# A change to a kernel

A Trainium2 kernel in raw Bass. Each change is traced through the code before it is run; then its result is given, and at the end why.

## The inputs

From the reference program:

~~~python
D_MODEL = 1024
BATCH = 1
SEQ = 512
DEPTH = 1
C_CONV = 512
CONV_WIDTH = 31
RW_HEADS = 8
RW_HEAD_DIM = 64
RW_WIDTH = RW_HEADS * RW_HEAD_DIM
LORA_W = 32
LORA_A = 32
LORA_G = 96
N_BRANCH = 2
PK_HEADS = 8
PK_DIM = 256
PK_HALF = PK_DIM // 2
N_KEYS = 128
N_EXPERTS = N_KEYS * N_KEYS
PK_TOPK = 16
EXPERT_BLOCK = 128
NORM_EPS = 1e-6
LN_EPS = 1e-5
GN_EPS = 64e-5
COL_CONV = 2 * C_CONV
COL_RKV = 3 * RW_WIDTH
COL_LORA = LORA_W + LORA_A + LORA_G
COL_GATE = N_BRANCH * D_MODEL
D_IN = COL_CONV + COL_RKV + COL_LORA + COL_GATE
kernel_name = 'hybrid_conv_rwkv7_peer_block'
_drawn_inputs = setup_inputs
def setup_inputs(seed: int = 0) -> dict:
    key = jax.random.key(seed)
    ks = jax.random.split(key, 40)
    f32 = jnp.float32
    L = DEPTH
    def nrm(k, shape, std):
        return jax.random.normal(k, shape, f32) * std
    def ones_noise(k, shape, base=1.0):
        return base + 0.05 * jax.random.normal(k, shape, f32)
    return {
        'x': jax.random.normal(ks[0], (BATCH, SEQ, D_MODEL), f32),
        'norm_mix_g': ones_noise(ks[1], (L, D_MODEL)),
        'w_in': nrm(ks[2], (L, D_MODEL, D_IN), D_MODEL ** -0.5),
        'conv_dw': nrm(ks[3], (L, CONV_WIDTH, C_CONV), CONV_WIDTH ** -0.5),
        'conv_dw_b': nrm(ks[4], (L, C_CONV), 0.02),
        'conv_ln_g': ones_noise(ks[5], (L, C_CONV)),
        'conv_ln_b': nrm(ks[6], (L, C_CONV), 0.02),
        'conv_pw': nrm(ks[7], (L, C_CONV, D_MODEL), C_CONV ** -0.5),
        'conv_pw_b': nrm(ks[8], (L, D_MODEL), 0.02),
        'rw_mu': jax.random.uniform(ks[9], (L, COL_RKV + COL_LORA), f32),
        'rw_w0': jax.random.uniform(ks[10], (L, RW_WIDTH), f32, -5.0, -1.0),
        'rw_w2': nrm(ks[11], (L, LORA_W, RW_WIDTH), 0.3 * LORA_W ** -0.5),
        'rw_a0': nrm(ks[12], (L, RW_WIDTH), 0.1),
        'rw_a2': nrm(ks[13], (L, LORA_A, RW_WIDTH), LORA_A ** -0.5),
        'rw_g2': nrm(ks[14], (L, LORA_G, RW_WIDTH), LORA_G ** -0.5),
        'rw_k_k': ones_noise(ks[15], (L, RW_WIDTH), 0.85),
        'rw_k_a': ones_noise(ks[16], (L, RW_WIDTH)),
        'rw_r_k': nrm(ks[17], (L, RW_HEADS, RW_HEAD_DIM), 0.1),
        'rw_gn_g': ones_noise(ks[18], (L, RW_WIDTH)),
        'rw_gn_b': nrm(ks[19], (L, RW_WIDTH), 0.02),
        'rw_w_o': nrm(ks[20], (L, RW_WIDTH, D_MODEL), RW_WIDTH ** -0.5),
        'w_out': nrm(ks[21], (L, D_MODEL, D_MODEL), D_MODEL ** -0.5),
        'norm_ffn_g': ones_noise(ks[22], (L, D_MODEL)),
        'peer_wq': nrm(ks[23], (L, D_MODEL, PK_HEADS * PK_DIM), D_MODEL ** -0.5),
        'peer_keys': nrm(ks[24], (L, PK_HEADS, 2, N_KEYS, PK_HALF), PK_HALF ** -0.5),
        'peer_u': nrm(ks[25], (L, N_EXPERTS, D_MODEL), D_MODEL ** -0.5),
        'peer_v': nrm(ks[26], (L, N_EXPERTS, D_MODEL), 0.25),
        'norm_f_g': ones_noise(ks[27], (D_MODEL,)),
    }
def setup_inputs(seed=0):
    import zlib
    import numpy as np
    out = dict(_drawn_inputs(seed))
    spreads = {}
    factors = {'conv_dw_b': 3.136,
     'conv_ln_b': 4.842,
     'conv_pw_b': 3.677,
     'rw_w2': 5.589,
     'rw_a0': 3.529,
     'rw_k_k': 12.095,
     'rw_gn_g': 3.119,
     'rw_gn_b': 15.329,
     'conv_ln_g': 3.101,
     'norm_ffn_g': 3.207}
    for name, (base, spread) in spreads.items():
        noise = np.random.default_rng([zlib.crc32(name.encode()), seed]).standard_normal(out[name].shape)
        drawn = base * np.exp(spread * noise) if base else spread * noise
        out[name] = __import__('jax').numpy.asarray(drawn.astype(out[name].dtype))
    for name, factor in factors.items():
        out[name] = (out[name] * factor).astype(out[name].dtype)
    return out
~~~

## The kernel

This version passes the check below. Parts that the changes do not touch are left out, as marked.

~~~python
from contextlib import ExitStack
import numpy as np
import concourse.bass as bass
from concourse import mybir
F32 = mybir.dt.float32
F32R = mybir.dt.float32r
U32 = mybir.dt.uint32
U16 = mybir.dt.uint16
ALU = mybir.AluOpType
ACT = mybir.ActivationFunctionType
AX = mybir.AxisListType
P = 128
D, T = 1024, 512
DC = D // P
CB = 512 // P
TAPS = 31
HEADS, HD = 8, 64
CHUNK = 64
TT = T // P
LW, LA, LG = 32, 32, 96
PKH, TOPK, NK = 8, 16, 128
NORM_EPS, LN_EPS, GN_EPS = 1e-6, 1e-5, 64e-5
C_ID, C_M1024, C_M512, C_HEAD1, C_CENTER, C_IOTA = range(6)
# ... lines 24 to 41 left out
PRE = 2
NG = NK // G
DT = TT - 1
TD = DT * P
T_W = 32
NTB = TD // T_W
WI = TD // (2 * T_W)
NPRE = PRE * NG
PRE_W = 4 * WI
PRE_T = NPRE - PRE_W
SR = 8
# ... lines 53 to 56 left out
def build(nc, xT, consts, smalls, sels, reset, vecs, wlora, wall, w2a2, g2, keysT, uT, u_tab, v_tab, gfrow,
          w_dram, g_dram, gate_dram, y):
    def at(name, kb, shape, dt=F32):
        return nc.alloc_sbuf_tensor_at(name, shape, dt, offset=16512 + int(kb * KB))
# ... lines 61 to 78 left out
    cdev = at("cdev", 80.875, [P, TT])
# ... lines 80 to 85 left out
    hH = at("hH", 93, [P, DC, T], F32R)
    hL = at("hL", 109, [P, DC, T], F32R)
# ... lines 88 to 90 left out
    wloH = at("wloH", 130.25, [P, DC, LW + LA + LG], F32R)
    wloL = at("wloL", 135.5, [P, DC, LW + LA + LG], F32R)
    sq = at("sq", 191, [P, DC, T])
    root4 = at("root4", 80.90625, [P, TT])
# ... lines 95 to 138 left out
    h2H = at("h2H", 93, [P, DC, T], F32R)
    h2L = at("h2L", 109, [P, DC, T], F32R)
# ... lines 141 to 147 left out
    h2f = at("h2f", 173, [P, DC, T])
# ... lines 149 to 161 left out
    et = at("et", 76, [P, 3, TD])
# ... lines 163 to 167 left out
    uH = at("uH", 28, [P, 2, DC, P], F32R)
    uL = at("uL", 36, [P, 2, DC, P], F32R)
    vraw = at("vraw", 44, [P, G, D])
    vH = at("vH", 60, [P, G, D], F32R)
    vL = at("vL", 76, [P, G, D], F32R)
    ge = at("ge", 183, [P, 2, TD])
    aH = at("aH", 125, [P, G, TD], F32R)
    aL = at("aL", 131, [P, G, TD], F32R)
    gl = at("gl", 137, [P, 2, PRE, TD])
    af = at("af", 3, [P, 2, TD])
    wg = at("wg", 157, [P, 2, NTB, G, T_W])
# ... lines 179 to 185 stand in the diff
    spa = at("spa", 186.375, [P, SR])
    ssq = at("ssq", 186.5, [P, TT])
    rtok = at("rtok", 11.5, [P, TT])
    rsf = at("rsf", 186.5625, [P, TT])
    gfb = at("gfb", 36, [P, D])
    yo = at("yo", 12, [P, TT, D])
    sqj = at("sqj", 28, [P, D])
    def C(i):
        return cst[:, i, :]
    def vc(name, i=0, n=1, rows=P):
        o = VOFF[name] + i
        return vec[0:rows, o:o + n]
    def bc1(a, n):
        return a.unsqueeze(2).broadcast_to([P, a.shape[1], n, a.shape[2]])
    def bc2(a, n):
        return a.unsqueeze(3).broadcast_to([P, a.shape[1], a.shape[2], n])
    def bc(col, n):
        return col.unsqueeze(2).broadcast_to([P, col.shape[1], n])
    def small(i):
        return sml[:, i, :].unsqueeze(1).unsqueeze(1).broadcast_to([P, 2, CB, HD])
# ... lines 206 to 209 left out
    def half(q):
        return slice(HD * q, HD * q + HD)
    def tile(t):
        return slice(t * P, (t + 1) * P)
# ... lines 214 to 234 left out
    with ExitStack() as ctx:
        def sem(name):
            return ctx.enter_context(nc.semaphore(name))
        units = [ctx.enter_context(nc.psum_tensor(f"unit{i}", [P, 2, 512], F32)) for i in range(4)]
        bank = [units[i // 2][:, i % 2, :] for i in range(8)]
        filled = [sem(f"bank{i}_filled") for i in range(8)]
        taken = [sem(f"bank{i}_taken") for i in range(8)]
# ... lines 242 to 252 left out
        h_new, h_high, h_split = sem("h_new"), sem("h_high"), sem("h_split")
# ... lines 254 to 271 left out
        best_sub, best_exp, oh2_ready, batch_begun = (sem(n) for n in [
            "best_sub", "best_exp", "oh2_ready", "batch_begun"])
        g_stored = [sem(f"g{i}_stored") for i in range(2)]
        ee_picked, ee_ready = sem("ee_picked"), sem("ee_ready")
        rh_ready, wmm_done, wst_ready = sem("rh_ready"), sem("wmm_done"), sem("wst_ready")
        wst_stored = [sem(f"wst{i}_stored") for i in range(2)]
        u_loaded = [sem(f"u{i}_loaded") for i in range(G)]
        v_loaded = [sem(f"v{i}_loaded") for i in range(G)]
        wg_loaded = [sem(f"wg{i}_loaded") for i in range(2)]
        uh_ready, ul_ready, scores_done, gelu_ready = (sem(n) for n in [
            "uh_ready", "ul_ready", "scores_done", "gelu_ready"])
        act_ready, ah_ready, al_ready = sem("act_ready"), sem("ah_ready"), sem("al_ready")
# ... lines 284 to 290 stand in the diff
        y_ready, y_stored = sem("y_ready"), sem("y_stored")
        block = ctx.enter_context(nc.Block())
        acc = [units[0], units[1], units[3]]
        def parts(t):
            return [slice(0, 512), slice(512, D)] if t == DT - 1 else [slice(0, D)]
        def wait_low(eng, q, g):
            mine = [x for x in range(G) if (x in POOL_V) == (g in POOL_V)]
            eng.wait_ge(vl_pool if g in POOL_V else vl_dve, len(mine) * q + mine.index(g) + 1)
        def wait_filled(eng, name):
            eng.wait_ge(filled[turn[name][0]], turn[name][1])
        def wait_taken(eng, name):
# ... lines 302 to 306 left out
        def ps(name):
            return bank[turn[name][0]]
# ... lines 309 to 311 left out
        def _(pe):
            def begin(name, b):
# ... lines 314 to 318 left out
                return bank[b]
# ... lines 320 to 334 left out
            def mm(out, lhsT, rhs, start=True, stop=True):
                return pe.matmul(out, lhsT, rhs, start=start, stop=stop, skip_group_check=True)
            def mm3(out, lH, lL, rH, rL, first, last):
                mm(out, lH, rH, first, False)
                mm(out, lH, rL, False, False)
                return mm(out, lL, rH, False, last)
            def high_then_low(o, n, xH, xL, k0, k1, parts=None):
                for k in range(k0, k1):
# ... lines 343 to 351 left out
                    last = mm(o[:, :], w[:, n % WSPL, c, :], x[:, c, :], k == 0, k == 3 * DC - 1)
# ... lines 353 to 356 left out
            def mean_square(name, b, total, nth):
                o = begin(name, b)
                pe.wait_ge(sum_grown, (nth + 1) * DC)
                mm(o[:, :], C(C_M1024), total[:, :]).then_inc(filled[b], 1)
            def piece(n, k0, k1):
                o = begin(f"w{n}", 6 + n % 2) if k0 == 0 else bank[6 + n % 2]
                last = high_then_low(o, n, hH, hL, k0, k1)
                if k1 == 3 * DC:
                    last.then_inc(fill_sem(f"w{n}"), 1)
            def first_half(n):
                piece(n, 0, 12)
            def second_half(n):
                piece(n, 12, 3 * DC)
# ... lines 370 to 372 left out
            def idle(count, n):
                for _ in range(count):
                    mm(bank[7][:, 0:n], zeros[:, 0:P], zeros[:, 0:n])
            pe.wait_ge(idle_ready, 1)
            idle(9, T)
            pe.wait_ge(s_first, 32)
            o = begin("ms1", 0)
            pe.wait_ge(sum_grown, DC)
            for t in range(TT):
                last = mm(o[:, t:t + 1], rs[:, tile(t)], C(C_M1024)[:, 0:1], t == 0, t == TT - 1)
            last.then_inc(fill_sem("ms1"), 1)
# ... lines 384 to 399 stand in the diff
            def among(n, k0, k1, small):
                for k in range(k0, k1):
                    piece(n, k, k + 1)
                    if small:
                        small.pop(0)()
                assert not small
            def key_norms(n, k0, k1):
                u = begin_unit("knorm")
                pe.wait_ge(kk_squared, CB)
                def one(t, i):
                    last = mm(u[:, 0, t * HEADS:(t + 1) * HEADS], sqk[:, i, tile(t)], sel[:, i, :],
# ... lines 411 to 414 left out
            def to_channels(o, col):
                for i in range(CB):
                    for q in range(2):
                        hd = q * CB + i
                        last = mm(o[half(q), i * P:(i + 1) * P], col[:, hd:hd + 1].broadcast_to([P, HD]), C(C_ID))
                return last
            def low_rank(t):
                u = begin_unit(f"zw{t}", f"za{t}")
                for i in range(CB):
                    cols = slice(i * P, (i + 1) * P)
                    last_w = mm(u[:, 0, cols], w2a2_s[0:LW, cols], lwa[0:LW, tile(t)])
                    last_a = mm(u[:, 1, cols], w2a2_s[LW:LW + LA, cols], lwa[LW:LW + LA, tile(t)])
                last_w.then_inc(fill_sem(f"zw{t}"), 1)
                last_a.then_inc(fill_sem(f"za{t}"), 1)
# ... lines 429 to 432 left out
            def products(t, which):
# ... lines 434 to 438 left out
                for k, (name, l, r) in enumerate(names):
                    for i in range(CB):
                        cols = slice(256 * k + HD * i, 256 * k + HD * i + HD)
                        for q, p in ((0, 0), (1, 1), (0, 1), (1, 0)):
                            last = mm(u[half(p), q, cols], f[l][half(q), i, half(p)], f[r][half(q), i, half(p)])
                    last.then_inc(fill_sem(f"{name}{t}"), 1)
                if which == 2:
                    for k in range(2):
                        last = mm(u[:, k, 256:512], C(C_HEAD1), pk[:, 2 * k:2 * k + 2, :])
                    last.then_inc(fill_sem(f"rk{t}"), 1)
            def token_major(t):
                pe.wait_ge(feats_ready, t + 1)
                for parts in ((("nktT", nkt), ("vT", v_in[:, :, tile(t)])), (("beT", be), ("keT", ke))):
                    u = begin_unit(*[f"{name}{t}" for name, _ in parts])
                    for k, (name, src) in enumerate(parts):
                        for i in range(CB):
                            last = pe.transpose(u[:, k, i * P:(i + 1) * P], src[:, i, :], C(C_ID))
                        last.then_inc(fill_sem(f"{name}{t}"), 1)
            def by_head(o, l, r, n=HD):
                for hd in range(HEADS):
                    for p in range(2):
                        last = mm(o[half(p), hd * n:(hd + 1) * n], l[half(p), hd, :], r[half(p), hd, :])
# ... lines 461 to 467 left out
            def blocks_of(u, k, hp, to, l, l_at, r, r_at):
                i, o, s = to[hp]
                assert l_at[hp][1] == r_at[hp][1] == i
                cols = slice(256 * k + HD * (s % 4), 256 * k + HD * (s % 4) + HD)
                return mm(u[half(o), s // 4, cols], l[half(i), l_at[hp][2], :], r[half(i), r_at[hp][2], :])
# ... lines 473 to 516 left out
            def solved(t):
# ... lines 518 to 521 left out
                for k in range(2):
                    for hd in range(4):
                        for p in range(2):
                            last = mm(u[half(p), k, hd * P:(hd + 1) * P],
# ... lines 526 to 528 left out
            def transfer(t):
# ... lines 530 to 534 left out
                for i in range(CB):
                    for p, q in ((0, 0), (1, 1), (0, 1), (1, 0)):
                        hd = q * CB + i
                        last = mm(u[half(q), p, i * P:(i + 1) * P], ws[s][half(p), hd, 0:HD], bm[s][half(p), hd, :])
                last.then_inc(fill_sem(f"at{t}"), 2)
            def inputs(t, n, k0, k1):
# ... lines 541 to 544 left out
                for i in range(CB):
                    if i == CB // 2:
                        piece(n, k0, k1)
                    for f in range(4):
                        for p, q in ((0, 0), (1, 1), (0, 1), (1, 0)):
# ... lines 550 to 555 left out
                            last = mm(o, l, r, i == 0 and f == 0, i == CB - 1 and f == 3)
# ... lines 557 to 563 left out
            def chain(c):
# ... lines 565 to 568 left out
                for i in range(CB):
                    for q in range(2):
                        last = mm(u[half(q), 0, i * HD:(i + 1) * HD], trans[t % 2][half(q), p, i, :], s_[half(q), i, :])
                last.then_inc(fill_sem(f"CH{c}"), 1)
            def state_out(t):
                u = begin_unit(f"SR{t}")
                wait_taken(pe, f"rt{t}")
                for p in range(2):
# ... lines 577 to 579 left out
                    for i in range(CB):
                        for q in range(2):
                            o = i * P + p * CHUNK
                            last = mm(u[half(q), 0, o:o + CHUNK], s_[half(q), i, :],
                                      r_in[half(q), i, t * P + p * CHUNK:t * P + (p + 1) * CHUNK])
                last.then_inc(fill_sem(f"SR{t}"), 1)
            def centre(t):
                u = begin_unit(f"gc{t}")
                wait_taken(pe, f"SR{t}")
                mm(u[:, 0, :], C(C_CENTER), yt[:, :, tile(t)]).then_inc(fill_sem(f"gc{t}"), 1)
            def group_square(t):
                u = begin_unit(f"gv{t}")
                pe.wait_ge(ysq_ready, t + 1)
                for i in range(CB):
                    last = mm(u[:, 0, 0:HEADS], gsq[:, i, :], sel[:, i, :], i == 0, i == CB - 1)
                last.then_inc(fill_sem(f"gv{t}"), 1)
            def group_back(t):
                u = begin_unit(f"gr{t}", f"gg{t}")
                for i in range(CB):
                    last = mm(u[:, 1, i * P:(i + 1) * P], g2_s[:, i * P:(i + 1) * P], lgs[:, tile(t)])
# ... lines 600 to 602 left out
            def conv_mean():
                u = begin_unit("cmean")
                pe.wait_ge(conv_out, CB)
                for i in range(CB):
                    last = mm(u[:, 0, :], C(C_M512), cy[:, i, :], i == 0, i == CB - 1)
                last.then_inc(fill_sem("cmean"), 1)
            def conv_square(n, k0, k1):
                u = begin_unit("cvar")
                def one(t, i):
                    pe.wait_ge(cy_sq, i + 1)
                    last = mm(u[:, 0, t:t + 1], csq[:, i, tile(t)], C(C_M512)[:, 0:1],
                              t == 0 and i == 0, t == TT - 1 and i == CB - 1)
                    if (t, i) == (TT - 1, CB - 1):
                        last.then_inc(fill_sem("cvar"), 1)
                among(n, k0, k1, [lambda t=t, i=i: one(t, i) for i in range(CB) for t in range(TT)])
            def conv_back():
# ... lines 619 to 625 stand in the diff
                    units_free()
                    pe.wait_ge(s_small, 32)
                    key_norms(n, 0, 3 * DC)
                    continue
                elif n == 6:
                    pe.wait_ge(lora_ready, 2)
                    low_rank(0)
                elif n == 7:
                    norm_back(0)
                whole(n)
            products(0, 0)
            products(0, 1)
            piece(12, 0, 6)
            products(0, 2)
            piece(12, 6, 12)
            low_rank(1)
            second_half(12)
# ... lines 643 to 650 stand in the diff
            piece(14, 21, 24)
            token_major(1)
            masked_value(0, 1)
            def level(lv, n, a, b, beside=()):
                level_x(lv, a, b)
                first_half(n)
                level_n(lv, a, b)
                for step, t in beside:
                    step(t)
                second_half(n)
            level(0, 15, 0, 1, [(low_rank, 2)])
# ... lines 662 to 670 left out
            piece(20, 15, 18)
# ... lines 672 to 674 left out
            piece(20, 21, 24)
# ... lines 676 to 704 left out
            piece(30, 15, 18)
# ... lines 706 to 708 left out
            piece(30, 21, 24)
            piece(31, 0, 3)
            chain(5)
            state_out(2)
            piece(31, 3, 12)
# ... lines 714 to 716 left out
            piece(31, 12, 24)
# ... lines 718 to 721 left out
            piece(32, 16, 24)
# ... lines 723 to 731 left out
            for d in range(DC):
                n = W_P + d
                pe.wait_ge(wh_ready, n + 1)
                for name, b, c0, xH, xL, ready, per in ((f"pw{d}", 2 * (d % 2), 0, cyH, cyL, cy_ready, 1),
                                                        (f"wo{d}", 2 * (d % 2) + 1, CB, oH, oL, o_ready, 0)):
                    o = begin(name, b)
                    for c in range(CB):
                        if d == 0:
                            pe.wait_ge(ready, c + 1 if per else TT)
                        mm(o[:, :], wH[:, n % WSPL, c0 + c, :], xH[:, c, :], c == 0, False)
                        mm(o[:, :], wH[:, n % WSPL, c0 + c, :], xL[:, c, :], False, False)
                    pe.wait_ge(wl_ready, n + 1)
                    for c in range(CB):
                        last = mm(o[:, :], wL[:, n % WSPL, c0 + c, :], xH[:, c, :], False, c == CB - 1)
# ... lines 746 to 748 left out
            def key_scores(m):
# ... lines 750 to 752 left out
                for t in range(TT):
                    last = mm(o[:, t * P:(t + 1) * P], qt[:, m % 2, t * P:(t + 1) * P], keys[:, m, :])
                last.then_inc(fill_sem(f"sc{m}"), 1)
            for m in range(2 * PKH):
                project(f"q{m}", 3 + m % 2, W_Q + m, xgH, xgL, None if m else xg_split)
                if m:
                    key_scores(m - 1)
                else:
                    mean_square("ms2", 7, rs2, 1)
            key_scores(2 * PKH - 1)
            o = begin("rt", 5)
# ... lines 764 to 777 stand in the diff
                for c in range(DC // 2):
                    last = pe.transpose(o[:, c * P:(c + 1) * P], x1[:, 4 * k + c, TD:], C(C_ID))
                last.then_inc(fill_sem(f"xs{k}"), 1)
            def scores(n, s, quarter=None):
                for k in range(3 * DC) if quarter is None else range(6 * quarter, 6 * quarter + 6):
                    if k == 0:
                        pe.wait_ge(uh_ready, n + 1)
                        pe.wait_ge(gelu_ready, n + 1)
                    if k == 2 * DC:
                        pe.wait_ge(ul_ready, n + 1)
                    c = k // 2 if k < 2 * DC else k - 2 * DC
                    u = uH if k < 2 * DC else uL
                    x = h2L if k < 2 * DC and k % 2 else h2H
                    last = mm(bank[4 + s][:, 0:TD], u[:, s, c, :], x[:, c, 0:TD], k == 0, k == 3 * DC - 1)
                    if k == 3 * DC - 1:
# ... lines 793 to 798 stand in the diff
            def across(name, b, src):
                o = begin(name, b)
                for t in range(DT):
                    last = pe.transpose(o[:, tile(t)], src(t), C(C_ID))
                last.then_inc(fill_sem(name), 1)
            pe.sem_inc(wmm_done, 4)
            scores(PRE_T - 4, 0)
            scores(PRE_T - 3, 1)
# ... lines 807 to 816 stand in the diff
                for j in range(4):
                    for b in range(4):
                        batch = 16 * i + 4 * j + b
                        pe.wait_ge(oh2_ready, batch + 1)
                        pe.wait_ge(rh_ready, batch + 1)
                        pe.wait_ge(wst_ready, batch + 1)
                        o = bank[6 + b % 2]
                        for k in range(4):
                            last = mm(o[:, k * P:(k + 1) * P], oh2[:, b, k, :], rh[:, b, k, :])
                        last.then_inc(wmm_done, 1)
                        scores(PRE_T + 4 * i + j, j % 2, b)
            pe.wait_ge(wst_ready, 2 + 16 * WI)
            for t in range(DT):
                for c in range(DC):
                    last = pe.matmul(acc[t][:, c // 4, (c % 4) * P:(c % 4 + 1) * P], x1[:, c, tile(t)], C(C_ID),
# ... lines 832 to 834 left out
            def unit(q, g, final=False):
                pe.wait_ge(al_ready, G * q + g + 3)
                wait_low(pe, q, g)
                for t in range(DT):
                    for l, r in ((aH, vH), (aH, vL), (aL, vH)):
                        for k in range(2):
                            last = mm(acc[t][:, k, :], l[:, g, tile(t)], r[:, g, k * 512:(k + 1) * 512], False, final)
# ... lines 842 to 845 left out
            def group(q, more):
                for g in range(G):
                    unit(q, g, not more and g == G - 1)
                    if more and g % 2:
                        scores(NPRE + 2 * (q + 1) + g // 2, g // 2)
            scores(NPRE, 0)
            scores(NPRE + 1, 1)
# ... lines 853 to 858 left out
        def _(sp):
            for i in range(4):
                part = slice(2 * i, 2 * i + 2)
# ... lines 862 to 879 left out
            def load_u(row, slot):
                src = uT[row] if isinstance(row, int) else uT[bass.ds(row, 1)].rearrange("o p c n -> p (o c) n")
                sp.dma_start(uraw[:, slot, :, :], src).then_inc(u_loaded[slot], 16)
# ... lines 883 to 898 left out
            with sp.Fori(0, PRE_T // 4) as i:
# ... lines 900 to 906 left out
            def beside_w(i, last):
                for j in range(4):
                    n = PRE_T + 4 * i + j
                    sp.wait_ge(ul_ready, n + 1)
                    load_u(G * (j // 2) + PRE + j % 2 if last else pre_row(PRE_T // 4 + i + 1, j), j)
# ... lines 912 to 951 left out
            sp.dma_start(gfb[:, :], gfrow).then_inc(gf_loaded, 16)
            outs = [(t, cols) for t in (DT, *range(DT)) for cols in parts(t)]
            for n, (t, cols) in enumerate(outs):
                sp.wait_ge(y_ready, n + 1)
                sp.dma_start(y[t, :, cols], yo[:, t, cols]).then_inc(y_stored, 16)
            sp.wait_ge(y_stored, 16 * len(outs))
        @block.scalar
        def _(act):
            def fn(out, in_, f, **kw):
                return act.activation(out, in_, f, **kw)
# ... lines 962 to 969 left out
            def split_h(n):
# ... lines 971 to 975 left out
                fn(wH[:, n % WSPL, :, :], wraw[:, n % WRAW, :, :], ACT.Copy).then_inc(wh_ready, 1)
            act.wait_ge(zero_ready, 1)
            fn(root4[:, 0:1], glu[:, 0, 0:1], ACT.Sqrt)
# ... lines 979 to 983 left out
            fn(wloH[:, :, :], wlo[:, :, :], ACT.Copy).then_inc(wloh_ready, 1)
            wait_filled(act, "ms1")
            act.wait_ge(s_first, 32)
            fn(root4[:, :], ps("ms1")[:, 0:TT], ACT.Sqrt, bias=vc("eps", 0)).then_inc(take_sem("ms1"), 1)
            split_h(0)
            split_h(1)
            for c in range(DC):
                act.wait_ge(h_new, c + 1)
                fn(hH[:, c, :], h[:, c, :], ACT.Copy).then_inc(h_high, 1)
            for name, dst, n, col in (("lora_a", lwa, LW + LA, 12), ("lora_b", lgs, LG, 13)):
                wait_filled(act, name)
                fn(dst[0:n, :], ps(name)[0:n, :], ACT.Copy, scale=omu[0:n, col:col + 1]).then_inc(lora_part, 1)
# ... lines 996 to 999 left out
            def decay_and_a(t):
# ... lines 1001 to 1008 left out
                for i in range(CB):
                    fn(kn[:, i, :], k_in[:, i, tile(t)], ACT.Copy, scale=vc("kk", i))
# ... lines 1011 to 1014 left out
            def r_scaled(t):
                if t:
                    wait_filled(act, f"rk{t - 1}")
                for i in range(CB):
                    last = fn(pk[:, i, :], r_in[:, i, tile(t)], ACT.Copy, scale=vc("rk", i))
# ... lines 1020 to 1025 left out
            for n in range(W_CONV):
                wait_filled(act, f"w{n}")
                dst = {"k": k_in, "r": r_in, "v": v_in}[KRV[n // CB]]
                fn(dst[:, n % CB, :], ps(f"w{n}")[:, :], ACT.Copy, scale=omu[:, n:n + 1]).then_inc(lerp_part, 1)
# ... lines 1030 to 1056 left out
            def token_copies(t):
                s = t % 2
                for k, (name, dst) in enumerate((("nktT", nm[s][:, :, 0:HD]), ("vT", v_tok[s][:, :, :]),
                                                 ("beT", bm[s][:, :, 0:HD]), ("keT", ke_tok[s][:, :, :]))):
                    wait_filled(act, f"{name}{t}")
                    fn(heads(dst), pu(f"{name}{t}")[:, k % 2, :].rearrange("p (c q n) -> p q c n", q=2, n=HD),
                       ACT.Copy).then_inc(take_sem(f"{name}{t}"), 1)
            def value_copies(a, b):
                for k, t in enumerate((a, b)):
                    wait_filled(act, f"MV{t}")
                    fn(nm[t % 2][:, :, HD:], pu(f"MV{t}")[:, k, :].rearrange("p (c n) -> p c n", n=HD),
                       ACT.Copy).then_inc(take_sem(f"MV{t}"), 1)
            def inverse_copies(lv, a, b):
                for i, t in enumerate((a, b)):
                    for k, (name, dst) in enumerate((("N", nn), ("NT", nt))):
# ... lines 1072 to 1074 left out
                        cols = 256 * (i if lv in (0, 4) else k)
                        fn(dst[t % 2][:, :, :].rearrange("p (q c) n -> p q (c n)", q=2),
                           pu(f"{name}{lv}_{t}")[:, :, cols:cols + 256], ACT.Copy).then_inc(
                               take_sem(f"{name}{lv}_{t}"), 1)
            def solved_copy(t):
                wait_filled(act, f"WS{t}")
                fn(ws[t % 2][:, :, :].rearrange("p a b -> p (a b)"), pu(f"WS{t}")[:, :, :].rearrange("p a b -> p (a b)"),
                   ACT.Copy).then_inc(take_sem(f"WS{t}"), 1)
            def input_copies(t):
                wait_filled(act, f"Y{t}")
                fn(bst[t % 2][:, :, :, :].rearrange("p a b c -> p a (b c)"), pu(f"B{t}")[:, :, 0:256],
                   ACT.Copy).then_inc(take_sem(f"B{t}"), 1)
                wait_taken(act, f"rk{t}")
                fn(by_chunk(yt, t), pu(f"Y{t}")[:, :, 256:].rearrange("p q (c n) -> p q c n", n=CHUNK),
                   ACT.Copy).then_inc(take_sem(f"Y{t}"), 1)
# ... lines 1090 to 1094 left out
            def centred(t):
# ... lines 1096 to 1098 left out
                src = pu(f"gc{t}")[:, 0, :].rearrange("p (c n) -> p c n", n=P)
                fn(gsq[:, :, :], src, ACT.Square).then_inc(ysq_ready, 1)
                fn(yt[:, :, tile(t)], src, ACT.Copy).then_inc(take_sem(f"gc{t}"), 1)
# ... lines 1102 to 1105 left out
            def o_split(t):
                wait_taken(act, f"gg{t}")
                fn(oH[:, :, tile(t)], yt[:, :, tile(t)], ACT.Copy).then_inc(o_high, 1)
# ... lines 1109 to 1176 left out
            fn(cdev[:, :], pu("cvar")[:, 0, 0:TT], ACT.Sqrt, bias=vc("eps", 1)).then_inc(take_sem("cvar"), 1)
# ... lines 1178 to 1181 left out
            for i in range(CB):
                if i < CB - 1:
                    act.wait_ge(cy_scaled, i + 1)
                else:
                    wait_taken(act, "cdev")
# ... lines 1187 to 1190 left out
            for i in range(CB):
                act.wait_ge(cy_swish, i + 1)
                fn(cyH[:, i, :], cy[:, i, :], ACT.Copy).then_inc(cy_high, 1)
            o_split(3)
            after_fill(34)
            after_fill(35)
            for d in range(DC):
                wait_filled(act, f"wo{d}")
                split_h(W_P + d + 2)
                act.wait_ge(mixed, d + 1)
                fn(mixH[:, d, :], mm_[:, d % 2, :], ACT.Copy).then_inc(mix_high, 1)
            for d in range(DC):
                wait_filled(act, f"wout{d}")
                split_h(W_OUT + d + 2)
                wait_taken(act, f"wout{d}")
                fn(xgH[:, d, :], x1[:, d, :], ACT.Copy, scale=vc("gffn", d)).then_inc(xg_high, 1)
# ... lines 1207 to 1213 stand in the diff
                    wait_filled(act, f"sc{m - 2}")
                fn(qt[:, m % 2, :], ps(f"q{m}")[:, :], ACT.Copy).then_inc(take_sem(f"q{m}"), 1)
                split_h(W_Q + m + 2)
                if m == 0:
                    wait_filled(act, "ms2")
                    root(rs2[:, :], "ms2", 0).then_inc(take_sem("ms2"), 1)
                elif 2 <= m < DC + 2:
                    act.wait_ge(h_new, DC + m - 1)
                    fn(h2H[:, m - 2, :], h2f[:, m - 2, :], ACT.Copy).then_inc(h_high, 1)
                if m == 2 * PKH - 2:
                    act.wait_ge(wl_ready, NW)
                    act.wait_ge(u_loaded[0], 16)
                    fn(uH[:, 0, :, :], uraw[:, 0, :, :], ACT.Copy).then_inc(uh_ready, 1)
            wait_filled(act, "rt")
            fn(rtok[:, :], ps("rt")[:, 0:TT], ACT.Copy).then_inc(take_sem("rt"), 1)
            for name, dst in (("ht", h2T), ("xs", accs)):
                for k in range(2):
                    wait_filled(act, f"{name}{k}")
                    fn(dst[:, k * 512:(k + 1) * 512], ps(f"{name}{k}")[:, :], ACT.Copy).then_inc(
                        take_sem(f"{name}{k}"), 1)
            def u_high(n, lap, slot):
                act.wait_ge(u_loaded[slot], 16 * lap + 16)
                if not (isinstance(n, int) and n < 2):
                    act.wait_ge(scores_done, n - 1)
                fn(uH[:, slot % 2, :, :], uraw[:, slot, :, :], ACT.Copy).then_inc(uh_ready, 1)
            def gelu(n, s):
                act.wait_ge(scores_done, n + 1)
                fn(ge[:, s, :], bank[4 + s][:, 0:TD], ACT.Gelu).then_inc(gelu_ready, 1)
            def ahead(n0, i, j):
# ... lines 1243 to 1254 left out
            with act.Fori(1, PRE_T // 4 - 1) as i:
# ... lines 1256 to 1258 left out
            def across_copy(j, name):
                wait_filled(act, name)
                fn(et[:, j, :], ps(name)[:, 0:TD], ACT.Copy).then_inc(take_sem(name), 1)
            last = PRE_T // 4 - 1
# ... lines 1263 to 1277 left out
            def w_batches(i, j):
                for b in range(4):
                    act.wait_ge(wmm_done, 4 + 16 * i + 4 * j + b + 1)
                    o = 4 * (4 * (j % 2) + b)
                    fn(wst[:, j // 2, :, o:o + 4].rearrange("p e t -> p t e"),
                       bank[6 + b % 2][:, :].rearrange("p (t e) -> p t e", t=4), ACT.Copy).then_inc(wst_ready, 1)
            def beside_w(i, first):
                for j in range(4):
# ... lines 1286 to 1288 left out
                    ahead(PRE_T, i, j + 1)
                    act.wait_ge(g_stored[j % 2], 16 * (PRE_T // 2 + 2 * i + j // 2))
                    gelu(PRE_T + 4 * i + j, j % 2)
            ahead(PRE_T, 0, 0)
# ... lines 1293 to 1295 left out
            def a_high(q, g):
                act.wait_ge(act_ready, G * q + g + 1 + G)
                act.wait_ge(unit_done, G * q + g + 1)
                fn(aH[:, g, :], af[:, g % 2, :], ACT.Copy).then_inc(ah_ready, 1)
            def v_high(q, g):
                act.wait_ge(v_loaded[g], 16 * q + 16)
                act.wait_ge(unit_done, G * q + g + 1)
                fn(vH[:, g, :], vraw[:, g, :], ACT.Copy).then_inc(vh_ready, 1)
# ... lines 1304 to 1334 left out
            def square_sum(n, t, src):
                if n:
                    act.wait_ge(squared, n)
                fn(sqj[:, :], src, ACT.Square, accum_out=ssq[:, t:t + 1]).then_inc(squared, 1)
# ... lines 1339 to 1346 left out
        def _(dve):
# ... lines 1348 to 1382 left out
            dve.reciprocal(root4[:, :], root4[:, :]).then_inc(inverse4, 1)
            dve.wait_ge(rs_spread, 1)
            for c in range(DC + 1):
                if c < DC:
                    stt(h[:, c, :], xin[:, c, :], vc("gmix", c), bank[3][:, :], ALU.mult, ALU.mult).then_inc(h_new, 1)
                if c:
                    dve.wait_ge(h_high, c)
                    tt(hL[:, c - 1, :], h[:, c - 1, :], hH[:, c - 1, :], ALU.subtract).then_inc(h_split, 1)
# ... lines 1391 to 1412 left out
            def features_b(t, beside=None):
# ... lines 1414 to 1430 left out
                ends = pend[:, t].unsqueeze(3).broadcast_to([P, CB, 2, CHUNK])
# ... lines 1432 to 1516 left out
            def ends_diagonal(t):
                wait_filled(dve, f"NT4_{t}")
                return tick(tt(trans[t % 2][:, :, :, :], small(S_ID),
                               pend[:, t].rearrange("p c q -> p q c").unsqueeze(3).broadcast_to([P, 2, CB, HD]),
                               ALU.mult))
            def transfers(t, mark):
                src = pu(f"at{t}")[:, :, :].rearrange("p q (c n) -> p q c n", n=P)
                wait_filled(dve, f"rt{t}")
                after(mark)
                tt(trans[t % 2][:, :, :, :], src[:, :, :, 0:HD], trans[t % 2][:, :, :, :], ALU.add).then_inc(
                    take_sem(f"at{t}"), 1)
                tt(by_chunk(r_in, t), src[:, :, :, HD:], by_chunk(r_in, t), ALU.add).then_inc(take_sem(f"rt{t}"), 1)
# ... lines 1529 to 1536 left out
            def state_added(t):
                wait_filled(dve, f"SR{t}")
                wait_taken(dve, f"Y{t}")
                if t:
                    dst, src = yt[:, :, tile(t)], pu(f"SR{t}")[:, 0, :].rearrange("p (c n) -> p c n", n=P)
                else:
                    dst = yt[:, :, CHUNK:P]
                    src = pu(f"SR{t}")[:, 0, :].rearrange("p (c n) -> p c n", n=P)[:, :, CHUNK:]
                tt(dst, src, dst, ALU.add).then_inc(take_sem(f"SR{t}"), 1)
            def group_inverse(t):
                wait_taken(dve, f"gv{t}")
                dve.reciprocal(gdev[:, t, :], gdev[:, t, :]).then_inc(gdev_ready, 1)
# ... lines 1549 to 1628 left out
            group_inverse(0)
# ... lines 1630 to 1633 left out
            group_inverse(1)
# ... lines 1635 to 1657 left out
                last = tt(cy[:, i, :], cy[:, i, :], pu("cmean")[:, 0, :], ALU.subtract)
            last.then_inc(take_sem("cmean"), 1)
            after_fill(31)
            state_added(3)
            wait_taken(dve, "cvar")
            dve.reciprocal(cdev[:, :], cdev[:, :]).then_inc(cdev_ready, 1)
            group_inverse(2)
            after_fill(32)
            wait_filled(dve, "cdev")
            for i in range(CB):
                last = tt(cy[:, i, :], cy[:, i, :], pu("cdev")[:, 0, :], ALU.mult)
                if i < CB - 1:
                    last.then_inc(cy_scaled, 1)
            last.then_inc(take_sem("cdev"), 1)
            group_out(2)
            group_inverse(3)
            for i in range(2):
                dve.wait_ge(cy_act, 2 * i + 2)
                tt(cy[:, i, :], cy[:, i, :], csig[:, i, :], ALU.mult).then_inc(cy_swish, 1)
            group_out(3)
            o_low(2)
            for i in range(2, CB):
                dve.wait_ge(cy_act, 2 * i + 2)
                tt(cy[:, i, :], cy[:, i, :], csig[:, i, :], ALU.mult).then_inc(cy_swish, 1)
            after_fill(33)
            for i in range(CB):
                dve.wait_ge(cy_high, i + 1)
                tt(cyL[:, i, :], cy[:, i, :], cyH[:, i, :], ALU.subtract).then_inc(cy_ready, 1)
            o_low(3)
            after_fill(34)
# ... lines 1688 to 1723 left out
            for m in range(2 * PKH):
                if m < DC:
                    stt(h2f[:, m, :], x1[:, m, :], vc("gffn", m), rs2[:, :], ALU.mult, ALU.mult).then_inc(h_new, 1)
# ... lines 1727 to 1748 left out
            flat_sum = gsum[:, :, :].rearrange("p a b -> p (a b)")
            def gates_below_best():
                tick(dve.tensor_copy(gsum[:, :, :], best[:, :, :, 0]))
                after()
                tt(rows, rows, bc(flat_sum, TOPK), ALU.subtract).then_inc(best_sub, 1)
            def gates_divided():
                dve.wait_ge(best_exp, 1)
                tick(dve.tensor_reduce(flat_sum, rows, AX.X, ALU.add))
                after()
                tick(dve.reciprocal(flat_sum, flat_sum))
                after()
# ... lines 1760 to 1765 stand in the diff
                after()
                for hd in range(PKH):
                    cd = cand[:, hd].rearrange("p a b -> p (a b)")
                    tick(dve.max(best[:, t, hd, 0:8], cd))
                    after()
                    tick(dve.max_index(ci[:, t, hd, 0:8], best[:, t, hd, 0:8], cd))
                    tick(dve.match_replace(cscr[:, hd % 2, :], best[:, t, hd, 0:8], cd, -3.0e38))
                    after()
                    tick(dve.max(best[:, t, hd, 8:16], cscr[:, hd % 2, :]))
                    after()
                    tick(dve.max_index(ci[:, t, hd, 8:16], best[:, t, hd, 8:16], cscr[:, hd % 2, :]))
# ... lines 1777 to 1788 left out
                for j in range(2):
                    tick(tt(oneh[:, j], cw[:, j, :, :].unsqueeze(1).broadcast_to([P, TOPK, TOPK, PKH]),
# ... lines 1791 to 1809 left out
            stt(idx[:, :], ee[:, DT, 0, :], float(NK), ee[:, DT, 1, :], ALU.mult, ALU.add).then_inc(idx_ready, 1)
# ... lines 1811 to 1815 left out
            dve.tensor_copy(et[:, 0, :], ps("e1T")[:, 0:TD]).then_inc(take_sem("e1T"), 1)
            dve.wait_ge(ul_ready, PRE_T)
            u_low(PRE_T, 0)
            for name in ("e1T", "e2T", "gtT"):
                wait_taken(dve, name)
            with dve.Fori(0, WI) as i:
                for j in range(4):
                    for b in range(4):
                        dve.wait_ge(wmm_done, 16 * i + 4 * j + b + 1)
                        for k in range(4):
                            tok = bass.ds(2 * T_W * i + 16 * j + 4 * b + k, 1)
                            ins = tsc(rh[:, b, k, :], C(C_IOTA), et[:, 0, tok], et[:, 2, tok],
                                      ALU.is_equal, ALU.mult)
                            if k >= POOL_HOT:
                                ins = tsc(oh2[:, b, k, :], C(C_IOTA), et[:, 1, tok], None, ALU.is_equal)
                        ins.then_inc(rh_ready, 1)
                        if b == 2:
                            u_low(PRE_T + 4 * i + j + 1, (j + 1) % 4)
            def weigh(i, par, g):
# ... lines 1835 to 1840 left out
                src = gl[:, par, g, :] if g < PRE else ge[:, g - PRE, :]
                tt(af[:, g % 2, :].rearrange("p (b t) -> p b t", t=T_W), src.rearrange("p (b t) -> p b t", t=T_W),
# ... lines 1843 to 1866 left out
            wait_taken(dve, "ht1")
# ... lines 1868 to 1914 left out
            dve.wait_ge(gf_loaded, 16)
            for n, t in enumerate((DT, *range(DT))):
# ... lines 1917 to 1919 left out
                src = accs[:, :] if t == DT else acc[t][:, :, :].rearrange("p a b -> p (a b)")
                for cols in parts(t):
                    stt(yo[:, t, cols], src[:, cols], rsf[:, t:t + 1], gfb[:, cols], ALU.mult, ALU.mult).then_inc(
                        y_ready, 1)
        @block.gpsimd
        def _(pool):
# ... lines 1926 to 1939 left out
            pool.tensor_tensor(wloL[:, :, :], wlo[:, :, :], wloH[:, :, :], ALU.subtract).then_inc(wlol_ready, 1)
# ... lines 1941 to 1954 left out
            for m in range(2 * PKH - 2):
# ... lines 1956 to 1960 left out
                if 2 <= m < DC + 2:
                    pool.wait_ge(h_high, DC + m - 1)
                    pool.tensor_tensor(h2L[:, m - 2, :], h2f[:, m - 2, :], h2H[:, m - 2, :],
                                       ALU.subtract).then_inc(h_split, 1)
# ... lines 1965 to 1976 left out
            with pool.Fori(0, PRE_T // 4) as i:
# ... lines 1978 to 1980 left out
            pool.wait_ge(idx_ready, 1)
            def hots(i):
                pool.tensor_copy(e2s[:, :], et[:, 1, bass.ds(2 * T_W * i, 2 * T_W)]).then_inc(pool_order, 1)
                pool.wait_ge(pool_order, i + 1)
                for j in range(4):
                    for b in range(4):
                        pool.wait_ge(wmm_done, 16 * i + 4 * j + b + 1)
                        pool.sem_inc(batch_begun, 1)
                        for k in range(POOL_HOT):
                            tok = 16 * j + 4 * b + k
                            ins = pool.tensor_scalar(oh2[:, b, k, :], C(C_IOTA), e2s[:, tok:tok + 1], None,
# ... lines 1992 to 2016 left out
def constants():
    i, j = np.arange(P)[:, None], np.arange(P)[None, :]
    c = np.zeros((NCONST, P, P), np.float32)
    c[C_ID] = i == j
    c[C_M1024], c[C_M512] = 1.0 / D, 1.0 / 512
    c[C_HEAD1] = i // HD == j // HD
    c[C_CENTER] = c[C_ID] - c[C_HEAD1] / HD
# ... lines 2024 to 2037 left out
    reset = np.broadcast_to((np.arange(T) % CHUNK != 0).astype(np.float32), (P, T))
# ... lines 2039 to 2041 left out
def kernel(x, norm_mix_g, w_in, conv_dw, conv_dw_b, conv_ln_g, conv_ln_b, conv_pw, conv_pw_b,
# ... lines 2043 to 2068 left out
    cols = {"gmix": columns(norm_mix_g[0]), "dw": dw, "dwb": columns(conv_dw_b[0]), "lng": columns(conv_ln_g[0]),
# ... lines 2070 to 2075 left out
    arrays = {
# ... lines 2077 to 2081 left out
        "vecs": np.concatenate([cols[n] for n, _ in VEC], 1),
# ... lines 2083 to 2090 left out
        "gfrow": np.broadcast_to(np.asarray(norm_f_g), (P, D)),
# ... lines 2092 to 2098 left out
    args["g_dram"] = nc.dram_tensor("g_dram", (NPRE, P, TD), F32, kind="Internal").ap()
# ... lines 2100 to 2104 left out
~~~

## The check

Each version is built for the chip and then run in the instruction-level simulator with its race detector on. The run must end, and the outputs must be finite and agree with the reference within bounds. A version can fail by a data race, a semaphore race, a deadlock, NaN or inf, wrong values, a read of memory that it has not written, or a refusal by the build. The simulator fills memory that was never written with NaN and refuses most reads of bytes that still belong to an earlier tile. The race detector takes semaphore waits and drains, with what follows from them, as order. Queue order serves between TensorE's matmuls and transposes, except in the row-tile case below; on another engine it does not order a compute instruction's write after an earlier compute instruction's read, whatever the distance. It also counts as data races, when nothing orders them, two engines on one PSUM bank and 32-partition quadrant, reads included; two matmuls from different row tiles of one tiling mode into one bank and quadrant; and two Pool instructions in which different Q7 cores both read or both write the same 16 partitions, the cores being counted from each operand's start partition. A wait on an engine's compute instruction covers its earlier compute instructions. Most reads of SBUF or PSUM bytes last written under another tensor's name are refused, padding included.

## Change 1, to the kernel above

~~~diff
--- before.py
+++ after.py
@@ -179,7 +179,6 @@
     h2T = at("h2T", 187, [P, D])
     accs = at("accs", 177, [P, D])
     idx = at("idx", 9, [P, P], U32)
-    identr = at("identr", 11, [P, P], F32R)
     ring = [at(f"ring{k}", o, [P, D]) for k, o in enumerate(RING)]
     spd = at("spd", 186.25, [P, SR])
     spg = at("spg", 186.3125, [P, SR])
@@ -284,7 +283,7 @@
         vh_ready, unit_done, acc_begun, tile_done = (sem(n) for n in [
             "vh_ready", "unit_done", "acc_begun", "tile_done"])
         vl_dve, vl_pool = sem("vl_by_dve"), sem("vl_by_pool")
-        ident_ready, idx_ready, gf_loaded = sem("ident_ready"), sem("idx_ready"), sem("gf_loaded")
+        idx_ready, gf_loaded = sem("idx_ready"), sem("gf_loaded")
         row_loaded = [sem(f"row{k}_loaded") for k in range(SR)]
         row_used, sp_gelu, sp_gated = sem("row_used"), sem("sp_gelu"), sem("sp_gated")
         squared, rooted, inverted = sem("squared"), sem("rooted"), sem("inverted")
@@ -384,16 +383,19 @@
             idle(1, 256)
             pe.wait_ge(inverse4, 1)
             for t in range(TT):
-                last = mm(bank[3][:, tile(t)], root4[:, t:t + 1].broadcast_to([P, P]), C(C_ID))
+                last = pe.transpose(bank[3][:, tile(t)], root4[:, t:t + 1].broadcast_to([P, P]), C(C_ID))
             last.then_inc(rs_spread, 1)
             idle(3, T)
             pe.wait_ge(wlol_ready, 1)
             lora = [(begin(name, b)[0:n, :], slice(lo, lo + n))
                     for name, b, lo, n in (("lora_a", 1, 0, LW + LA), ("lora_b", 2, LW + LA, LG))]
             for c in range(DC):
+                pe.wait_ge(h_high, c + 1)
+                for o, cols in lora:
+                    mm(o, wloH[:, c, cols], hH[:, c, :], c == 0, False)
+                    mm(o, wloL[:, c, cols], hH[:, c, :], False, False)
                 pe.wait_ge(h_split, c + 1)
-                last_a, last_b = [mm3(o, wloH[:, c, cols], wloL[:, c, cols], hH[:, c, :], hL[:, c, :],
-                                      c == 0, c == DC - 1) for o, cols in lora]
+                last_a, last_b = [mm(o, wloH[:, c, cols], hL[:, c, :], False, c == DC - 1) for o, cols in lora]
             last_a.then_inc(fill_sem("lora_a"), 1)
             last_b.then_inc(fill_sem("lora_b"), 1)
             pe.wait_ge(s_cst, 48)
@@ -619,7 +621,7 @@
                 u = begin_unit("cdev")
                 pe.wait_ge(cdev_ready, 1)
                 for t in range(TT):
-                    last = mm(u[:, 0, tile(t)], cdev[:, t:t + 1].broadcast_to([P, P]), C(C_ID))
+                    last = pe.transpose(u[:, 0, tile(t)], cdev[:, t:t + 1].broadcast_to([P, P]), C(C_ID))
                 last.then_inc(fill_sem("cdev"), 1)
             for n in range(W_CONV):
                 if n == 5:
@@ -643,8 +645,9 @@
             norm_back(1)
             token_major(0)
             whole(13)
-            piece(14, 0, 18)
+            piece(14, 0, 15)
             products(1, 0)
+            piece(14, 15, 18)
             products(1, 1)
             piece(14, 18, 21)
             products(1, 2)
@@ -764,14 +767,11 @@
             for t in range(TT):
                 last = mm(o[:, t:t + 1], rs2[:, tile(t)], C(C_ID)[:, 0:1], t == 0, t == TT - 1)
             last.then_inc(fill_sem("rt"), 1)
-            pe.wait_ge(ident_ready, 1)
-            pe.wait_ge(h_split, 2 * DC)
+            pe.wait_ge(h_new, 2 * DC)
             for k in range(2):
                 o = begin(f"ht{k}", 6 + k)
                 for c in range(DC // 2):
-                    src = slice(c * P, (c + 1) * P)
-                    mm(o[:, src], h2H[:, 4 * k + c, TD:], identr[:, :], c == 0, False)
-                    last = mm(o[:, src], h2L[:, 4 * k + c, TD:], identr[:, :], False, c == DC // 2 - 1)
+                    last = pe.transpose(o[:, c * P:(c + 1) * P], h2f[:, 4 * k + c, TD:], C(C_ID))
                 last.then_inc(fill_sem(f"ht{k}"), 1)
             for k in range(2):
                 o = begin(f"xs{k}", 3 * k)
@@ -793,6 +793,7 @@
                         last.then_inc(scores_done, 1)
             for b in (4, 5):
                 pe.wait_ge(taken[b], takes[b])
+            pe.wait_ge(h_split, 2 * DC)
             with pe.Fori(0, PRE_T // 4 - 1) as i:
                 for j in range(4):
                     scores(4 * i + j, j % 2)
@@ -807,10 +808,12 @@
             scores(PRE_T - 2, 0)
             pe.wait_ge(ee_ready, 1)
             across("gtT", 2, lambda t: best[:, t].rearrange("p a b -> p (a b)"))
+            scores(PRE_T - 1, 1, 0)
             pe.wait_ge(ee_picked, TT)
             across("e2T", 1, lambda t: ee[:, t, 1, :])
             across("e1T", 0, lambda t: ee[:, t, 0, :])
-            scores(PRE_T - 1, 1)
+            for quarter in range(1, 4):
+                scores(PRE_T - 1, 1, quarter)
             for b in range(8):
                 pe.wait_ge(taken[b], takes[b])
             with pe.Fori(0, WI) as i:
@@ -1207,7 +1210,6 @@
                 if d >= 2:
                     act.wait_ge(sum_grown, DC + d - 1)
                 fn(sq2[:, d % 2, :], x1[:, d, :], ACT.Square).then_inc(sq_ready, 1)
-            fn(identr[:, :], C(C_ID), ACT.Copy).then_inc(ident_ready, 1)
             for m in range(2 * PKH):
                 wait_filled(act, f"q{m}")
                 if m >= 2:
@@ -1760,6 +1762,7 @@
                 tt(rows, rows, bc(flat_sum, TOPK), ALU.mult).then_inc(ee_ready, 1)
             after()
             dve.wait_ge(h_split, 2 * DC)
+            wait_filled(dve, "ht1")
             tick(dve.tensor_copy(iow[:, :, :], bc(C(C_IOTA)[:, 0:TOPK], PKH)))
             for t in range(TT):
                 tick(tt(cand[:, :, :, :], bc2(tv[:, t, 0], TOPK), bc1(tv[:, t, 1], TOPK), ALU.add))
~~~

### Trace

1. The hunks, in order.
 - `identr` (11 KB) is removed.
 - Semaphore `ident_ready` is removed.
 - The root4 spread into bank 3 becomes `pe.transpose`.
 - The lora loop waits on `h_high` first and on `h_split` before the low term, in banks 1 and 2.
 - The cdev spread becomes `pe.transpose`.
 - `piece(14, 15, 18)` moves behind `products(1, 0)`.
 - ht0/ht1 (banks 6, 7) become transposes of `h2f` and wait on `h_new`, not `h_split`.
 - `h_split` is waited for before the PE Fori.
 - The first quarter of `scores(PRE_T - 1, 1)` moves before e2T/e1T, with the other three after them.
 - ACT no longer writes `identr`.
 - DVE waits for ht1 before writing `iow`.

2. Removal of `identr`: its users were the two ht matmuls and the ACT copy, all removed. The semaphore is gone on both sides. No printed line names either any more, so this closes.

3. root4: `root4[:, t:t+1].broadcast_to([P, P])` is fp32 [128,128] in SBUF, and `C(C_ID)` is fp32. The old matmul gave out[m, n] = sum_k root4[k, t]·I[k, n] = root4[n, t], and the transpose gives the same. Output is fp32, 128 columns, four times into bank 3's 512 columns. `inverse4` still precedes and `rs_spread` still follows. These transposes leave nothing to accumulate. The values agree.

4. cdev: same form, `u[:, 0, tile(t)]`, after `cdev_ready`. The DVE still reads it behind `wait_filled(dve, "cdev")`. Closed by that line.

5. Lora, c = 0: wait h_high 1, then for each output wH·hH with start, wL·hH accumulating, then wait h_split 1, then wH·hL. c = 3: waits 4 and 4, no start flag. c = 7: waits 8 and 8, the last matmuls carry stop and the increments. The outputs are in separate banks 1 and 2, so one start does not clear the other's bits. ACT increments `h_high` after writing `hH[:, c, :]`, while DVE's subtraction waits `h_high` and increments `h_split`. `wlol_ready` is waited for; wloH is read by the Pool subtraction that precedes it. The three terms per c remain. No cycle: ACT's lora copy comes after all eight h copies.

6. Piece 14: `piece(14, 0, 15)`, `piece(14, 15, 18)`, `piece(14, 18, 21)`, `piece(14, 21, 24)` cover 0 to 24 in order, in bank 6. The products take a unit through `begin_unit`. The accumulation in bank 6 stays open across them exactly as it did across `products(1, 1)`; the zero region of another bank does not touch it. Order and count hold.

7. The split scores: k = 0 waits uh_ready and gelu_ready 40 (sizes give G = 4, NPRE = 64, PRE_W = 24, PRE_T = 40). Quarter 0 is k 0 to 5, then quarters 1 to 3 are 6 to 23, with the ul wait at k = 16. The output is bank 5, with start only at k = 0; across uses banks 2, 1, 0. Could the earlier wait at k = 0 face an ACT that sits on e2T? ACT lines 1263 to 1277 are left out, so that order cannot be settled from print.

8. DVE's new wait: ht1 is filled by PE after `h_new` 16, whose increments come in DVE's earlier m loop. The wait keeps later writes by DVE off h2f until PE has read it. By itself it covers only DVE's own writes, and those of another engine only behind a later DVE increment that this engine waits for. Which ACT writes fall on h2f?

9. Bytes. `hH` at 93 and `hL` at 109 with [P, 8, 512] fp32 confirm 16 KB per such tensor and KB = 1024. `h2f = at("h2f", 173, [P, DC, T])` spans 173 to 189 KB, 2 KB per c: c = 7 is 187 to 189, and its columns TD: (384 to 511) are 188.5 to 189. `h2T = at("h2T", 187, [P, D])` spans 187 to 191: its columns 0 to 511 are 187 to 189. So the first half of h2T is exactly h2f's chunk 7.

10. Order on that chunk. PE for k = 0 transposes h2f c = 0 to 3 into bank 6, and the last increments ht0's fill. PE for k = 1 transposes c = 4 to 7 into bank 7; its last reads `h2f[:, 7, TD:]`. ACT: `wait_filled(act, "ht0")`, then `fn(dst[:, 0:512], ...)` with dst = h2T, writing 187 to 189 KB. Is there anything between this write and PE's c = 7 read? ACT waits only for ht0, whose increment sits on a PE instruction before the four k = 1 transposes. PE's `begin("ht1", 7)` concerns bank 7, last used by ms2, whose root was taken in the m = 0 trip. ACT's wait for ht1 comes after the write. DVE's new wait does not order this write on ACT. The pair is unordered.

11. Was it ordered before? PE read h2H (93) and h2L (109) then, and it waited `h_split` 16 before ht0, so the h2f readers were finished when ACT wrote h2T. Now PE waits only `h_new` 16, and `h_split` comes after ht and xs. The last h2L subtraction, reading h2f chunk 7, therefore also loses its order before ACT's h2T write: ACT waits for no `h_split` in the printed lines there. That is a second unordered pair on the same bytes.

12. Other overlaps: `accs` at 177 lies on h2f chunks 2 and 3, but its copy waits xs0, which follows ht1 on PE. `ge` at 183 is written after scores, later than ht1. Those PE reads are covered, since matmuls complete in program order.

13. Weighing: steps 10 and 11 rest on printed lines and hold on every schedule, because no wait connects the accesses. If ACT happened to land first, PE would read bytes owned by h2T, but the unordered write and read are the fault itself. The open question of step 7 is only possible and comes later. The forecast is a data race between ACT's copy of ht0 into h2T and PE's transpose of h2f chunk 7.

Verdict before the run: it fails with a data race (chance of passing: 4 in 100).

### Result

The version failed with a data race.

~~~text
RaceCondition: Single-core race (core 0)
WRITE(h2T_184) without proper synchronization with prior op READ(h2f_153) which is PE instruction #3790, but this WRITE is only synchronized with PE instructions through #3786.
Prior Instruction I-4586 :  PE Matmult out=[dt.float32@unit3_set+896:[[1024, 128], [1, 128]]] in=[dt.float32@cst_49_set:[[768, 128], [1, 128]], dt.float32@h2f_153_set+3968:[[4096, 128], [1, 128]]] start_tensor_calc=True stop_tensor_calc=True is_transpose=True tile_size=(128, 128) tile_position=(0, 0)  update:S[bank7_filled]++1
Current Instruction I-7036 : ACT Activation wait:S[bank6_filled]>=19 out=[dt.float32@h2T_184_set:[[1024, 128], [1, 512]]] in=[dt.float32@unit3_set:[[1024, 128], [1, 512]], 0, 1, 0] func=ActivationFunctionType.Copy  update:S[bank6_taken]++1
~~~

## Trying a fix

Step 10 found it: PE #3790 reads `h2f` at element 3968 = 7*512+384, chunk 7, while ACT's `bank6_filled` >= 19 reaches only #3786, ht0's last transpose. ACT needs ht1's fill, and `h_split` 16 for the second pair, in step 11.

~~~diff
--- before.py
+++ after.py
@@ -1229,4 +1229,6 @@
             wait_filled(act, "rt")
             fn(rtok[:, :], ps("rt")[:, 0:TT], ACT.Copy).then_inc(take_sem("rt"), 1)
+            act.wait_ge(h_split, 2 * DC)
+            wait_filled(act, "ht1")
             for name, dst in (("ht", h2T), ("xs", accs)):
                 for k in range(2):
~~~

ht1's fill covers all eight transposes of `h2f`, and `h_split` 16 covers Pool's subtractions and, through Pool's `h_high` waits, ACT's own reads. PE fills bank 7 without needing ht0 taken, and ACT has made every `h_high` increment by then, so no cycle appears. The waits also guard `accs` and `ge`. The remaining risk is a left-out writer over `h2f`, or the score order left open in step 7. Chance of passing: 86 in 100.

The patched version passed the check.

The run confirms that the patched version is clean; it was not run on a chip. The wait for ht1 cures the fault and gives up the overlap of ACT's ht0 copy with PE's ht1 transposes. The `h_split` wait was not tested alone and likely adds order that is already there: ACT has passed `act.wait_ge(wl_ready, NW)`, whose increments stand in left-out lines. "ACT needs ... `h_split` 16" is therefore not proven.

## Why change 1 failed

The rule that decides comes from the check: semaphore waits and drains give the order between engines. Before the change, PE's ht matmuls read `h2H` and `h2L`, at 93 and 109 KB, behind `h_split` 16, so the first half of `h2T` overlapped nothing that PE still read.

The Trainium skill's architecture overview calls unsynchronised concurrent access to the same memory a real hazard, so a chip could transpose overwritten values (not run).

The trace in hindsight. The trace's forecast was right, and step 10 decided it, on the overlap computed in step 9.

Step 11's "second unordered pair" is not confirmed by any run. The subtraction of chunk 7 is Pool's, at m = 9, and ACT executes `act.wait_ge(wl_ready, NW)` at m = 14, before the `h2T` write. That wait likely orders the pair, but the increments of `wl_ready` are left out. Step 13's "10 and 11 rest on printed lines" is sure for step 10 alone.

Step 10's claim about bank 7's last user rests on the left-out bank of `key_scores`. The patched version keeps the split scores and passes, so step 7's doubt is closed.

To carry over. When an instruction's operand is moved to another buffer, add up that buffer's bytes against every later tile placed over it, and check that each writer there is ordered, by its own wait or through others, after the last moved read of the bytes it writes. A wait for the first group of results does not cover the reads of a later group.
